# A change to a kernel

A Trainium2 kernel in raw Bass. Each change is traced through the code before it is run; then its result is given, and at the end why.

## The inputs

From the reference program:

~~~python
D_MODEL = 1024
BATCH = 1
SEQ = 512
DEPTH = 1
HEAD_DIM = 64
MIX_WIDTH = D_MODEL
RWKV_WIDTH = MIX_WIDTH // 2
FOX_WIDTH = MIX_WIDTH - RWKV_WIDTH
RWKV_HEADS = RWKV_WIDTH // HEAD_DIM
FOX_HEADS = FOX_WIDTH // HEAD_DIM
DECAY_LORA = 64
AAA_LORA = 64
GATE_LORA = 128
RWKV_IN = 3 * RWKV_WIDTH + DECAY_LORA + AAA_LORA + GATE_LORA
FOX_IN = 3 * FOX_WIDTH + FOX_HEADS
IN_WIDTH = RWKV_IN + FOX_IN
RWKV_SPLITS = [RWKV_WIDTH, 2 * RWKV_WIDTH, 3 * RWKV_WIDTH,
               3 * RWKV_WIDTH + DECAY_LORA, 3 * RWKV_WIDTH + DECAY_LORA + AAA_LORA]
FOX_SPLITS = [FOX_WIDTH, 2 * FOX_WIDTH, 3 * FOX_WIDTH]
Q_BLOCK = 128
N_EXPERTS = 32
TOP_K = 4
D_FF = D_MODEL
MOE_BLOCK = 128
SWIGLU_ALPHA = 1.702
SWIGLU_LIMIT = 7.0
RMS_EPS = 1e-5
RWKV_GN_EPS = 64e-5
kernel_name = "hymba_rwkv7_fox_moe_layer"
_drawn_inputs = setup_inputs
def setup_inputs(seed: int = 0) -> dict:
    key = jax.random.key(seed)
    ks = jax.random.split(key, 25)
    L = DEPTH
    f32 = jnp.float32
    def nrm(k, shape, scale):
        return scale * jax.random.normal(k, shape, f32)
    return {
        "x": jax.random.normal(ks[0], (BATCH, SEQ, D_MODEL), f32),
        "attn_norm_g": 1.0 + nrm(ks[1], (L, D_MODEL), 0.02),
        "w_in": nrm(ks[2], (L, D_MODEL, IN_WIDTH), D_MODEL ** -0.5),
        "rwkv_mu": jax.random.uniform(ks[3], (L, RWKV_IN), f32),
        "rwkv_w0": jax.random.uniform(ks[4], (L, RWKV_WIDTH), f32, -6.0, -0.5),
        "rwkv_w_up": nrm(ks[5], (L, DECAY_LORA, RWKV_WIDTH), 0.5 * DECAY_LORA ** -0.5),
        "rwkv_a0": nrm(ks[6], (L, RWKV_WIDTH), 0.5),
        "rwkv_a_up": nrm(ks[7], (L, AAA_LORA, RWKV_WIDTH), AAA_LORA ** -0.5),
        "rwkv_g_up": nrm(ks[8], (L, GATE_LORA, RWKV_WIDTH), GATE_LORA ** -0.5),
        "rwkv_k_k": 0.85 + nrm(ks[9], (L, RWKV_WIDTH), 0.02),
        "rwkv_k_a": 1.0 + nrm(ks[10], (L, RWKV_WIDTH), 0.02),
        "rwkv_r_k": nrm(ks[11], (L, RWKV_HEADS, HEAD_DIM), 0.1),
        "rwkv_ln_w": 1.0 + nrm(ks[12], (L, RWKV_WIDTH), 0.02),
        "rwkv_ln_b": nrm(ks[13], (L, RWKV_WIDTH), 0.01),
        "fox_f_bias": jax.random.uniform(ks[14], (L, FOX_HEADS), f32, 1.0, 4.0),
        "fox_out_g": 1.0 + nrm(ks[15], (L, FOX_WIDTH), 0.02),
        "w_out": nrm(ks[16], (L, MIX_WIDTH, D_MODEL), MIX_WIDTH ** -0.5),
        "ffn_norm_g": 1.0 + nrm(ks[17], (L, D_MODEL), 0.02),
        "router_w": nrm(ks[18], (L, D_MODEL, N_EXPERTS), D_MODEL ** -0.5),
        "router_b": nrm(ks[19], (L, N_EXPERTS), 0.01),
        "expert_w1": nrm(ks[20], (L, N_EXPERTS, D_MODEL, 2 * D_FF), D_MODEL ** -0.5),
        "expert_b1": nrm(ks[21], (L, N_EXPERTS, 2 * D_FF), 0.01),
        "expert_w2": nrm(ks[22], (L, N_EXPERTS, D_FF, D_MODEL), D_FF ** -0.5),
        "expert_b2": nrm(ks[23], (L, N_EXPERTS, D_MODEL), 0.01),
        "final_norm_g": 1.0 + nrm(ks[24], (D_MODEL,), 0.02),
    }
def setup_inputs(seed=0):
    import zlib
    import numpy as np
    out = dict(_drawn_inputs(seed))
    spreads = {}
    factors = {'rwkv_w_up': 2.772,
     'rwkv_k_k': 3.683,
     'rwkv_ln_w': 3.328,
     'rwkv_ln_b': 6.506,
     'expert_b1': 8.0,
     'expert_b2': 8.0,
     'final_norm_g': 2.852}
    for name, (base, spread) in spreads.items():
        noise = np.random.default_rng([zlib.crc32(name.encode()), seed]).standard_normal(out[name].shape)
        drawn = base * np.exp(spread * noise) if base else spread * noise
        out[name] = __import__('jax').numpy.asarray(drawn.astype(out[name].dtype))
    for name, factor in factors.items():
        out[name] = (out[name] * factor).astype(out[name].dtype)
    return out
~~~

## The kernel

This version passes the check below. Parts that the changes do not touch are left out, as marked.

~~~python
import concourse.bass as bass
from concourse import mybir
from contextlib import ExitStack
import math
def hymba_layer(nc, x, attn_norm_g, w_in, mu, w0, w_up, a0, a_up, g_up, k_k, k_a, r_k, ln_w, ln_b,
                f_bias, out_g, w_out, ffn_norm_g, router_w, router_b, w1, b1, w2, b2, final_norm_g, out):
    f32 = mybir.dt.float32
    f32r = mybir.dt.float32r
    bf16 = mybir.dt.bfloat16
    i32 = mybir.dt.int32
    u32 = mybir.dt.uint32
    ALU = mybir.AluOpType
    ACT = mybir.ActivationFunctionType
    AX = mybir.AxisListType.X
    P = 128
    T, D = x.shape[1], x.shape[2]
    TT, KT = T // P, D // P
    H, N = r_k.shape[1], r_k.shape[2]
    HW = H * N
    JT = HW // P
# ... lines 21 to 46 left out
    LOW = 4
    DB = 1 << LOW
# ... lines 49 to 57 left out
    with ctx:
        end_of = {}
        def sb(name, shape, dt=f32):
# ... lines 61 to 65 left out
        def sem(name):
            return ctx.enter_context(nc.semaphore(name))
        slots = sb("slots", [P, CH, KT, CW])
        xs = sb("xs", [P, TT, D])
        hT = sb("hT", [P, KT, T])
# ... lines 71 to 99 left out
        fo = region(slot_flat[0], 4 * T, TT * HW).rearrange("p (b c) -> p b c", b=TT)
# ... lines 101 to 117 left out
        KAR = per_chunk(*(region(m, 0, H * 2 * C).rearrange("p (h t) -> p h t", h=H) for m in (qkf, CTf)))
        BR = per_chunk(*(region(m, o, H * C).rearrange("p (h t) -> p h t", h=H) for m, o in ((qkf, 2 * H * C), (Lf, 0))))
        MV = per_chunk(region(qkf, 3 * H * C + HW, HW), region(Lf, H * C + HW, HW))
# ... lines 121 to 124 left out
        U = per_chunk(region(fv2, TT * HW + 2 * HW, HW), region(XTf, HW, HW))
# ... lines 126 to 178 left out
        def vec(nm, j=None):
            a, n = VR[nm]
            return vecT[:, a:a + n] if j is None else vecT[:, a + j:a + j + 1]
# ... lines 182 to 191 left out
        OFF = (TT - 1) * P
# ... lines 193 to 195 left out
        DW = 2 * DB * DB
        dblock = stepm[:, 0:DW].rearrange("p (f r c) -> p f r c", f=2, c=DB)
        dprod = stepm[:, OFF + 2 * P:OFF + 4 * P].rearrange("p (f x) -> p f x", f=2)
        dinv = levmask[:, 0:LOW, :].rearrange("p l c -> p (l c)").rearrange("p (f r c) -> p f r c", f=2, c=DB)
# ... lines 200 to 261 left out
        banks = ctx.enter_context(nc.psum_tensor("banks", [P, 8, 512], f32))
        bank = [banks[:, b, :] for b in range(8)]
# ... lines 264 to 305 left out
        diag_written = [sem(f"diag_written{f}") for f in range(2)]
        diag_read = [sem(f"diag_read{f}") for f in range(2)]
# ... lines 308 to 314 stand in the diff
        state_ready = sem("state_ready")
        gn_rstd_ready = sem("gn_rstd_ready")
# ... lines 317 to 381 left out
        def put(name, b):
            plan[name] = (b, uses[b])
            uses[b] += 1
        U_ORDER = [12, 13, 14, 15, 0, 1, 2, 3, 4, 5, 6, 7, 8, 9, 10, 11, 16, 17, 18, 19, 20, 21, 22, 23, 24, 25]
        L_BEHIND = [19, 21, 23, 24]
        for tt in range(TT):
            for half in range(2):
                put(("hT", tt, half), 2 * tt + half)
        put(("vec",), 0)
        nrot = 0
        def rot(name):
            nonlocal nrot
            put(name, nrot % 8)
            nrot += 1
        for m in U_ORDER:
# ... lines 397 to 412 left out
            if m in L_BEHIND:
                for g in range(2):
                    rot(("L", L_BEHIND.index(m), g))
# ... lines 416 to 423 stand in the diff
            for lv in range(LOW, LEVELS):
                st += [("P", tt, lv, hf) for tt in pair for hf in range(2)]
                st += [("XT", tt, lv, hf) for tt in pair for hf in range(2)]
                if lv < LEVELS - 1:
                    st += [("X", tt, lv, hf) for tt in pair for hf in range(2)]
            return st
        def by_halves(pair):
            return [st for f in range(2) for st in inversion(pair) if st[-1] == f]
        def prepare(tt):
            tokens = [("vt", tt), ("bt", tt), ("kt", tt)]
            masked = [("KAR", tt, g, jj) for jj in range(2) for g in range(2)] + [("BR", tt, g) for g in range(2)]
            return [("kt", tt)] if tt == 0 else tokens + masked
        def between(a, b):
            st, taken = [], 0
            for n, stage in enumerate(a):
                st.append(stage)
                while taken * len(a) < (n + 1) * len(b) and taken < len(b):
                    st.append(b[taken])
                    taken += 1
                if stage[0] == "fox":
                    st.append(("foxT", stage[1]))
            return st
        fox_stages = [("fox", i) for i in range(FOX_STEPS)]
        rwkv_stages = [("KAR", 0, g, 0) for g in range(2)] + [("fvT", JT - 1), ("fox", 0)] + [("KAR", 0, g, 1) for g in range(2)] + [("foxT", 0)] \
# ... lines 448 to 457 stand in the diff
                        ("pos", 0), ("o", 2, 0), ("h2T", 1, 0), ("h2T", 1, 1), ("o", 2, 1), ("lg", 1),
                        ("h2T", 2, 0), ("h2T", 2, 1), ("pos", 1), ("o", 3, 0), ("lg", 2), ("h2T", 3, 0),
                        ("pos", 2), ("o", 3, 1), ("x0", 0), ("h2T", 3, 1), ("lg", 3), ("x0", 1), ("x0", 2),
                        ("pos", 3), ("x0", 3)]
# ... lines 462 to 467 left out
        for st in rwkv_stages:
            kind, tt = st[0], st[1]
            if kind == "fox":
                if tt < len(units):
                    put(("S", *units[tt]), tt % 2)
# ... lines 473 to 480 stand in the diff
            elif kind in ("X0", "P", "X", "XT"):
                put(st, 2 * (tt % 2) + nth_of[tt % 2] % 2)
# ... lines 483 to 488 stand in the diff
                put(st, 6)
            elif kind in ("vt", "bt", "kt", "KAR", "BR", "MV") and tt < 3:
                put(st, 4 + nth_of["p"] % (4 if tt == 0 and kind in ("KAR", "BR") else 2))
                nth_of["p"] += 1
            elif kind not in ("Y", "x0"):
                put(st, nth_of["r"] % 6)
                nth_of["r"] += 1
        def filled(eng, *name):
            b, n = plan[name]
            eng.wait_ge(bank_full[b], n + 1)
# ... lines 499 to 520 left out
        def _(sp):
            sp.dma_start(xs[:, 0, :], x[0, 0:P, :]).then_inc(x_in[0], 16)
            sp.dma_start(g1row, attn_norm_g.to_broadcast([P, D])).then_inc(g1_in, 16)
# ... lines 524 to 531 left out
            sp.dma_start(wff[:, :, :], w_in[0, :, w_in.shape[2] - H:].rearrange("(k p) f -> p k f", p=P)).then_inc(ff_in, 16)
            at = 0
            for src in (attn_norm_g, mu, w0, a0, k_k, k_a, None, out_g, ffn_norm_g):
                v = r_k[0].rearrange("h n -> (h n)") if src is None else src[0]
                n = v.shape[0] // P
                sp.dma_start(vec_rows[at:at + n, :], v.rearrange("(j p) -> j p", p=P)).then_inc(vec_in, 16)
                at += n
# ... lines 539 to 541 left out
            sp.dma_start(lnw[:, :], ln_w.to_broadcast([P, HW])).then_inc(small_in, 16)
            sp.dma_start(lnb[:, :], ln_b.to_broadcast([P, HW])).then_inc(small_in, 16)
            sp.dma_start(rw[:, :, :], router_w[0].rearrange("(k p) e -> p k e", p=P)).then_inc(small_in, 16)
            sp.dma_start(rb[:, :], router_b.to_broadcast([P, E])).then_inc(small_in, 16)
# ... lines 546 to 549 left out
            def write_blocks(j):
                sp.wait_ge(scm_ready, j + 1)
                for k in range(ND):
                    at = slice(k * DB, (k + 1) * DB)
                    sp.dma_start(diag_in[j, k].rearrange("m r c -> r m c"), L_all[at, j, :, at]).then_inc(diag_written[j // 2], 16)
            def read_blocks(f):
                sp.wait_ge(diag_written[f], 16 * 2 * ND)
                sp.dma_start(dblock[:, f].rearrange("p r c -> p (r c)"),
                             diag_in[2 * f:2 * f + 2].rearrange("j k m r c -> (j k m) (r c)")).then_inc(diag_read[f], 16)
            def write_inverses(f):
                sp.wait_ge(diag_inverted[f], 1)
                for jj in range(2):
                    sp.dma_start(diag_out[f].rearrange("k (m j g) r c -> (k m) j g (r c)", j=2, g=2)[:, jj],
                                 dinv[jj * P // 2:(jj + 1) * P // 2, f].rearrange("p r c -> p (r c)")).then_inc(inverse_written[f], 16)
                sp.wait_ge(xt_cleared, 1)
                sp.wait_ge(inverse_written[f], 16 * 2)
                for k in range(ND):
                    at = slice(k * DB, (k + 1) * DB)
# ... lines 568 to 588 left out
            sp.dma_start(g2row, ffn_norm_g.to_broadcast([P, D])).then_inc(g2_in, 16)
# ... lines 590 to 595 left out
            for r in range(FIRST):
                sp.sem_inc(raw_loaded[r], 16)
# ... lines 598 to 654 left out
        def _(pool):
            steps = [0]
            def step(ins):
                steps[0] += 1
                ins.then_inc(pool_step, 1)
                pool.wait_ge(pool_step, steps[0])
# ... lines 661 to 667 left out
            pool.sem_inc(consts_ready, 1)
# ... lines 669 to 672 left out
            pool.sem_inc(consts_ready, 1)
            def w_in_low_part(n):
                pool.wait_ge(u_hi_ready, n + 1)
                nc.gpsimd.tensor_tensor(u_lo[n % 2][:, :, :], w_in_raw[n // 2 % 2][:, :, n % 2 * P:(n % 2 + 1) * P],
                                        u_hi[n % 2][:, :, :], ALU.subtract).then_inc(u_lo_ready, 1)
# ... lines 678 to 703 left out
            step(nc.gpsimd.tensor_tensor(levmask[:, LOW:, :], blocks[:, LOW + 1:, :], blocks[:, LOW:LEVELS, :], ALU.subtract))
            w_in_low_part(5)
            pool.sem_inc(consts_ready, 1)
# ... lines 707 to 713 left out
            step(nc.gpsimd.tensor_copy(iotaE[:, :], iotaEi[:, :]))
            step(nc.gpsimd.tensor_copy(iotaO[:, :], iotaOi[:, :]))
            step(nc.gpsimd.tensor_copy(lane[:, 0:1], tokid[:, 0:1]))
# ... lines 717 to 723 stand in the diff
            pool.sem_inc(consts_ready, 1)
            w_in_low_part(6)
            w_in_low_part(7)
            step(nc.gpsimd.memset(zrow, 0.0))
            for q, rows in enumerate((h2_rows, x_sum)):
                pool.dma_start(rows[T:T + SPARE, :], zrow).then_inc(store_done[q], 16)
            for n in range(NPOS // NS):
                pool.dma_start(slot_tokens[n * NS * E:(n + 1) * NS * E, :].rearrange("(s e) a -> s e a", e=E), zero_i)\
# ... lines 732 to 745 stand in the diff
            nc.gpsimd.memset(XT.rearrange("p q f h t -> p (f q h t)"), 0.0).then_inc(xt_cleared, 1)
            def scale_y(tt):
                def heads(ap):
# ... lines 749 to 754 left out
                step(nc.gpsimd.tensor_tensor(heads(Yc), heads(Yc), gst[:, 1, :].unsqueeze(2).to_broadcast([P, H, N]), ALU.mult))
                step(nc.gpsimd.tensor_tensor(heads(Yq), heads(V[tt % 2]),
                                             bonus[:, tt, :].unsqueeze(2).to_broadcast([P, H, N]), ALU.mult))
# ... lines 758 to 763 left out
            for st in rwkv_stages:
                kind, tt = st[0], st[1]
                if kind == "X0" or kind == "P" and st[2] < LEVELS - 1:
# ... lines 767 to 770 left out
                            filled(pool, "P", tt - 2, LEVELS - 1, hf)
                    else:
                        filled(pool, *st)
# ... lines 774 to 779 stand in the diff
                    scale_y(tt - 1)
            filled(pool, "Y", TT - 1)
            pool.wait_ge(y_ready, TT)
# ... lines 783 to 796 left out
            def gather(b, q, reused=True):
                if reused:
                    pool.wait_ge(xt_full, b)
                    pool.sem_inc(waited, 1)
                nc.gpsimd.tensor_copy(idx[:, q:q + 1], idx_all[:, bass.ds(b, 1), 0]).then_inc(idx_copied, 1)
                pool.wait_ge(idx_copied, b)
                pool.sem_inc(waited, 1)
# ... lines 804 to 806 left out
            def add_rows(i, q, b, first=False):
# ... lines 808 to 814 left out
                pool.sem_inc(waited, 1)
                pool.indirect_dma_start(x_sum, bass.IndirectOffsetOnAxis(ap=idy[:, q:q + 1], axis=0),
                                        ob[0:NS, q, :], None, compute_op=ALU.add).then_inc(store_done[q], 16)
            pool.sem_inc(idy_copied, 1)
# ... lines 819 to 830 left out
            def overflow_tokens(j, q, counted):
                nc.gpsimd.tensor_copy(ovf_col[:, q:q + 1], ovf_at[:, bass.ds(j, 1)]).then_inc(ovf_offset, 1)
                pool.wait_ge(ovf_offset, counted)
                pool.sem_inc(waited, 1)
# ... lines 835 to 839 left out
                pool.sem_inc(waited, 1)
# ... lines 841 to 855 left out
        def fox_rms(act):
            act.wait_ge(fox_ms_ready, TT)
            nc.scalar.activation(fox_rms_of[:, :, :], fox_rms_of[:, :, :], ACT.Sqrt, bias=eps[:, 0:1], scale=1.0 / N)\
                .then_inc(fox_rms_ready, 1)
# ... lines 860 to 866 stand in the diff
            steps = [0]
            def step(ins):
                steps[0] += 1
                ins.then_inc(act_step, 1)
                act.wait_ge(act_step, steps[0])
# ... lines 872 to 879 left out
            def h_high_part(tt):
                for half in range(2):
                    filled(act, "hT", tt, half)
                    nc.scalar.copy(h_hi[:, half * 4:half * 4 + 4, tt * P:(tt + 1) * P],
                                   bank[plan[("hT", tt, half)][0]].rearrange("p (k t) -> p k t", k=4)).then_inc(h_hi_ready, 1)
# ... lines 885 to 901 left out
            def v_transposed(j):
# ... lines 903 to 907 left out
                nc.scalar.copy(foxv[:, :, j * P:(j + 1) * P], bank[plan[("fvT", j)][0]][:, :].rearrange("p (t c) -> p t c", t=TT))\
                    .then_inc(free_of(("fvT", j)), 1)
            def bonus_out(j):
                filled(act, "bonus", j)
                nc.scalar.copy(bonus[:, :, 2 * j:2 * j + 2], bank[plan[("bonus", j)][0]][:, 0:2 * TT].rearrange("p (t g) -> p t g", g=2))\
# ... lines 913 to 915 left out
            for i, m in enumerate(U_ORDER):
# ... lines 917 to 919 left out
                src = bank[plan[("u", m)][0]][:, :]
# ... lines 921 to 925 left out
                elif m < 18:
                    nc.scalar.mul(fqk[:, 0, m - 14, :], src, float(N) ** -0.5).then_inc(free_of(("u", m)), 1)
# ... lines 928 to 935 left out
                if m == 13:
# ... lines 937 to 939 left out
                    act.sem_inc(lora_ready, 1)
# ... lines 941 to 946 left out
                if m == 3:
                    act.wait_ge(consts_ready, 3)
                    for j in range(JT):
                        for nm, dst, bias in (("z", decay_s, "w0"), ("a", aT, "a0")):
                            filled(act, nm, j)
                            nc.scalar.activation(dst[:, j, :], bank[plan[(nm, j)][0]][:, :], ACT.Sigmoid,
                                                 bias=vec(bias, j)).then_inc(free_of((nm, j)), 1)
                if m == 11:
                    for tt in range(TT):
                        filled(act, "g", tt)
                        nc.scalar.copy(G[:, tt, :], bank[plan[("g", tt)][0]][:, :]).then_inc(free_of(("g", tt)), 1)
# ... lines 958 to 974 left out
                if m - 1 in L_BEHIND:
                    bonus_out(L_BEHIND.index(m - 1))
# ... lines 977 to 979 left out
            def exponentials(i):
                qb, h = units[i]
                keys = (qb + 1) * P
                act.wait_ge(negmax_ready, i + 1)
                if i >= 2:
                    filled(act, "PT", *units[i - 2])
                nc.scalar.activation(fP[:, i % 2, 0:keys], bank[i % 2][:, 0:keys], ACT.Exp, bias=nmx[:, i:i + 1],
                                     accum_out=rsum[:, i:i + 1]).then_inc(free_of(("S", qb, h)), 1)
# ... lines 988 to 1000 stand in the diff
            def y_deviation(tt):
                act.wait_ge(gn_var_ready, tt + 1)
# ... lines 1003 to 1011 left out
            for st in rwkv_stages:
                kind, tt, q = st[0], st[1], st[1] % 2
                if kind == "fox":
                    fox_step(tt)
                    continue
                if kind == "foxT":
                    fox_turn(tt)
# ... lines 1019 to 1024 stand in the diff
                    move(st, four_heads(Xm[:, q], st[2]), ps)
                elif kind == "X":
# ... lines 1027 to 1033 left out
                elif kind == "o":
                    if st == ("o", TT - 1, 1):
                        filled(act, "o", TT - 1, 0)
                        act.sem_inc(hi_ready, FIRST)
# ... lines 1038 to 1055 left out
                elif kind == "h2T" and st[2] == 1:
                    move(st, hT[:, 4:8, turned_in(tt)], ps.rearrange("p (k t) -> p k t", k=4))
                    if tt == TT - 1:
                        act.wait_ge(gain_ready, 2)
                        nc.scalar.mul(h2row[:, tt, :], h2row[:, tt, :], ss[:, tt:tt + 1]).then_inc(rows_scaled, 1)
# ... lines 1061 to 1067 left out
                elif kind in ("bt", "kt"):
                    if tt == 2:
                        filled(act, "state", tt - 2)
# ... lines 1071 to 1073 left out
                elif kind == "MV":
                    move(st, MV[tt], ps)
                elif kind == "Y" and tt >= 2:
                    y_deviation(tt)
                elif kind == "yT":
                    if tt == 0:
                        act.wait_ge(ct_ready, 2 * NC * (LEVELS - LOW))
                    move(st, hT[:, 0:JT, tt * P:(tt + 1) * P], ps.rearrange("p (j t) -> p j t", j=JT))
# ... lines 1082 to 1088 left out
            def scale_rows(q, b, stores, i, n_after, src=y_banks):
                act.wait_ge(store_done[q], stores * 16)
                wait_used(act, i, n_after)
                nc.scalar.mul(ob[0:NS, q, :].rearrange("p (h f) -> p h f", h=2), src,
# ... lines 1093 to 1121 left out
            act.sem_inc(y_scaled, 1)
# ... lines 1123 to 1128 left out
            for u in range(3, UNITS):
                if u == 4:
                    act.wait_ge(gT_full, 1)
                    nc.scalar.copy(gatesT[:, :], bank[6][0:3 * E, :]).then_inc(gatesT_split, 1)
# ... lines 1133 to 1146 left out
            act.dma_start(gfin, final_norm_g.rearrange("(a d) -> a d", a=1).to_broadcast([P, D])).then_inc(gfin_in, 16)
# ... lines 1148 to 1177 left out
        def _(pe):
# ... lines 1179 to 1185 left out
            pe.sem_inc(unit_used, HI + FIRST)
# ... lines 1187 to 1197 left out
            end(nc.tensor.transpose(ps[:, 0:vrow], vec_rows[:, :], ident[0:vrow, 0:vrow]), "vec")
# ... lines 1199 to 1231 left out
            for i, m in enumerate(U_ORDER):
# ... lines 1233 to 1257 left out
                if m in L_BEHIND:
                    lower_products(L_BEHIND.index(m))
                    bonus_products(L_BEHIND.index(m))
# ... lines 1261 to 1263 left out
            def scores_of_two(i):
                qb, j = units[i][0], units[i][1] // 2
# ... lines 1266 to 1278 left out
            def transposes(i):
                qb, h = units[i]
# ... lines 1281 to 1285 left out
            def values(i):
                qb, h = units[i]
                ps = bank[3]
# ... lines 1289 to 1299 left out
            def fo_transposes(qb):
                ps = begin("foT", qb)
                pe.wait_ge(fo_ready, qb + 1)
                for j in range(JT):
                    ins = nc.tensor.transpose(ps[:, j * P:(j + 1) * P], fo[:, qb, j * P:(j + 1) * P], ident[:, :])
                end(ins, "foT", qb)
            def fox_step(i):
                if i < len(units) and i % 2 == 0:
                    scores_of_two(i)
            def fox_turn(i):
                if 1 <= i <= len(units):
# ... lines 1311 to 1318 stand in the diff
                for j in range(JT):
                    ins = nc.tensor.transpose(ps[:, j * P:(j + 1) * P], src(j), ident[:, :])
# ... lines 1321 to 1332 left out
            def first_tokens(tt):
                if tt == 0:
                    for b in range(6, 8):
                        pe.wait_ge(bank_free[b], uses[b])
                    pe.sem_inc(xt_full, 1)
# ... lines 1338 to 1342 left out
                for k in range(KT):
                    ins = nc.tensor.matmul(bank[6 + k // 4][:, (k % 4) * NS:(k % 4 + 1) * NS], h2row[:, tt, k * P:(k + 1) * P],
# ... lines 1345 to 1349 left out
            for st in rwkv_stages:
                kind, tt, q = st[0], st[1], st[1] % 2
                if kind == "fox":
                    fox_step(tt)
                    continue
                if kind == "foxT":
                    fox_turn(tt)
# ... lines 1357 to 1362 stand in the diff
                    pe.wait_ge(xt_in[st[2]], 16 * ND)
                    for n in range(4):
# ... lines 1365 to 1399 left out
                elif kind == "KAR":
                    if st[2] == 0:
                        continue
# ... lines 1403 to 1411 left out
                elif kind == "BR":
                    if st[2] == 0:
                        continue
# ... lines 1415 to 1421 left out
                elif kind == "MV":
# ... lines 1423 to 1654 left out
        def _(dve):
            steps = [0]
            def step(ins):
                steps[0] += 1
                ins.then_inc(dve_step, 1)
                dve.wait_ge(dve_step, steps[0])
            tensor_tensor, tensor_scalar = nc.vector.tensor_tensor, nc.vector.tensor_scalar
            def heads_of(ap):
                return ap.rearrange("p (h v) -> p h v", h=H)
# ... lines 1664 to 1680 left out
            def take_transposed(name, tt, half):
                filled(dve, name, tt, half)
                b = plan[(name, tt, half)][0]
                nc.vector.tensor_copy(hT[:, half * 4:half * 4 + 4, turned_in(tt)],
                                      bank[b][:, :].rearrange("p (k t) -> p k t", k=4)).then_inc(free_of((name, tt, half)), 1)
            def split_transposed(tt):
                for half in range(2):
                    dve.wait_ge(h_hi_ready, 2 * tt + half + 1)
                    k = slice(half * 4, half * 4 + 4)
                    tensor_tensor(h_lo[:, k, tt * P:(tt + 1) * P],
                                  bank[plan[("hT", tt, half)][0]].rearrange("p (k t) -> p k t", k=4),
                                  h_hi[:, k, tt * P:(tt + 1) * P], ALU.subtract).then_inc(free_of(("hT", tt, half)), 1)
                    emptied(dve, "hT", tt, half)
                    dve.sem_inc(h_lo_ready, 1)
            dve.sem_inc(lo_ready, FIRST + RAW)
# ... lines 1696 to 1701 left out
            nc.vector.tensor_copy(vecT[:, 0:vrow], bank[0][:, 0:vrow]).then_inc(free_of(("vec",)), 1)
            emptied(dve, "vec")
            step(tensor_scalar(one_minus_ka, vec("ka"), -1.0, 1.0, ALU.mult, ALU.add))
            dve.sem_inc(vec_ready, 1)
# ... lines 1706 to 1710 left out
            tensor_tensor(ff_lo[:, :, :], wff[:, :, :], ff_hi[:, :, :], ALU.subtract).then_inc(ff_split, 1)
            dve.wait_ge(consts_ready, 2)
            def mix(nth, m):
# ... lines 1714 to 1722 left out
                nc.vector.scalar_tensor_tensor(dst, dst, vec("mu", m), cur, ALU.mult, ALU.add).then_inc(mixed, 1)
                dve.wait_ge(mixed, nth + 1)
            def take_squares(j):
# ... lines 1726 to 1729 left out
                dve.sem_inc(kksum_ready, 1)
            rwkv_order = [m for m in U_ORDER if m < 14]
            for nth, m in enumerate(rwkv_order):
                mix(nth, m)
                if m == 0:
# ... lines 1735 to 1737 left out
                    tensor_scalar(fz[0], bank[plan[("ff",)][0]][0:H, :], fb[:, 0:1], None, ALU.add).then_inc(free_of(("ff",)), 1)
                    emptied(dve, "ff")
                if m == 2:
                    step(tensor_scalar(fz[2], fz[0], 0.0, None, ALU.min))
                    dve.wait_ge(ffln_ready, 1)
                    step(tensor_tensor(fz[2], fz[1], fz[2], ALU.subtract))
                    step(nc.vector.memset(fz[0], 1.0))
                    step(nc.vector.tensor_tensor_scan(cf, fz[0], fz[2], 0.0, ALU.mult, ALU.add))
                if m == 3:
                    for g in range(2):
                        step(nc.vector.tensor_copy(cb[:, g, :], cf[:, :]))
                        step(tensor_tensor(cf[:, :], cf[:, :], cb[:, g, :], ALU.subtract))
# ... lines 1750 to 1754 left out
                if m < 4 or m > 7:
                    continue
# ... lines 1757 to 1764 left out
                step(tensor_tensor(dc, dc, mid[:, j, :].unsqueeze(2).to_broadcast([P, NC, C]), ALU.subtract))
                step(tensor_tensor(dend[:, j, 0:NC - 1], dc[:, 0:NC - 1, C - 1], mid[:, j, 1:NC], ALU.add))
                tensor_tensor(ds, dc, ds, ALU.subtract).then_inc(cum_ready, 1)
                step(tensor_scalar(BK[:, j, :, 0:C], BK[:, j, :, C:2 * C], vec("kk", j), None, ALU.mult))
                tensor_tensor(AR[:, j, :, 0:C], BK[:, j, :, 0:C], BK[:, j, :, 0:C], ALU.mult).then_inc(kksq_ready, 1)
            def take_lower(j):
                dve.wait_ge(elem_done, j + 1)
                for g in range(2):
                    filled(dve, "L", j, g)
                    tensor_tensor(L_all[:, j, g::2], bank[plan[("L", j, g)][0]].rearrange("p (q t) -> p q t", q=NC),
                                  maskSC[:, 0:C].unsqueeze(1).to_broadcast([P, NC, C]),
                                  ALU.mult).then_inc(free_of(("L", j, g)), 1)
                    emptied(dve, "L", j, g)
                dve.sem_inc(scm_ready, 1)
            for j in range(JT):
# ... lines 1780 to 1791 left out
                step(tensor_scalar(a_, a_, vec("ka", j), one_minus_ka[:, j:j + 1], ALU.mult, ALU.add))
                step(tensor_tensor(K_, K_, a_, ALU.mult))
                step(nc.vector.scalar_tensor_tensor(a_, R_, vec("rk", j), K_, ALU.mult, ALU.mult))
# ... lines 1795 to 1799 left out
            def finish_fox(qb):
                dve.wait_ge(values_done, H * (qb + 1))
                u0 = qb * H
                emptied(dve, "S", qb, H - 1)
# ... lines 1804 to 1809 stand in the diff
                    dve.wait_ge(diag_written[1], 16 * 2 * ND)
                step(tensor_tensor(heads_of(fsq), f, f, ALU.mult))
                nc.vector.tensor_reduce(fox_rms_of[:, qb, :], heads_of(fsq), AX, ALU.add).then_inc(fox_ms_ready, 1)
                dve.wait_ge(fox_ms_ready, qb + 1)
            def scale_fox(qb):
                f = heads_of(fo[:, qb, :])
                if qb == 0:
                    dve.wait_ge(fox_rms_ready, 1)
                    step(nc.vector.reciprocal(fox_rms_of[:, :, :], fox_rms_of[:, :, :]))
                tensor_tensor(f, f, per_head(fox_rms_of[:, qb, :]), ALU.mult).then_inc(fo_ready, 1)
# ... lines 1820 to 1822 left out
            def fox_step(i):
                if i < len(units) and i % 2 == 0:
                    for n in (i, i + 1):
                        filled(dve, "S", *units[n])
                        nc.vector.tensor_reduce(nmx[:, n:n + 1], bank[n % 2][:, 0:(units[n][0] + 1) * P], AX, ALU.max,
                                                negate=True).then_inc(negmax_ready, 1)
            def fox_turn(i):
                if 1 <= i <= len(units):
                    filled(dve, "PT", *units[i - 1])
                    if i >= 3:
                        dve.wait_ge(values_done, i - 2)
                    keys = (units[i - 1][0] + 1) * P
                    nc.vector.tensor_copy(fPT[:, (i - 1) % 2, 0:keys], bank[2][:, 0:keys])\
# ... lines 1836 to 1843 stand in the diff
                tensor_tensor(w_lo[n % LO][:, :, :], raw[n % RAW], w_hi[n % HI][:, :, :], ALU.subtract).then_inc(lo_ready, 1)
            def set_expert(q, e):
                nc.vector.tensor_copy(sel[:, q, :].unsqueeze(2), expert_row[:, bass.ds(e, 1)].unsqueeze(1).to_broadcast([P, NS, 1]))\
                    .then_inc(sel_set, 1)
            def take_positions(tt):
                filled(dve, "pos", tt)
                ps = bank[plan[("pos", tt)][0]]
# ... lines 1851 to 1857 left out
            def take_slots(tt):
                step(nc.vector.scalar_tensor_tensor(slotm[:, tt, :], pos[:, tt, :], float(E), iotaE[:, :], ALU.mult, ALU.add))
                step(tensor_tensor(slotk[:, tt], onehot[:, tt], slotm[:, tt].unsqueeze(1).to_broadcast([P, TOPK, E]), ALU.mult))
# ... lines 1861 to 1865 left out
            def dense_gates(tt):
                step(tensor_tensor(slotk[:, tt], onehot[:, tt], gates_of[:, tt].unsqueeze(2).to_broadcast([P, TOPK, E]), ALU.mult))
                step(nc.vector.tensor_reduce(all_gates[:, tt, 0, :], slotk[:, tt].rearrange("p k e -> p e k"), AX, ALU.add))
                nc.vector.tensor_copy(all_gates[:, tt, 1:3, :], all_gates[:, tt, 0:1, :].to_broadcast([P, 2, E])).then_inc(gates_set, 1)
            def parity(ap, g):
                return ap.rearrange("p (j g) t -> p j g t", g=2)[:, :, g, :]
            def four(ap):
                return ap.rearrange("p (h t) -> p h t", h=4)
# ... lines 1874 to 1897 stand in the diff
                    if tt == len(units):
                        dve.wait_ge(l_moved, 1)
# ... lines 1900 to 1902 left out
                    continue
                ps = bank[plan[st][0]][:, :] if st in plan else None
                if kind == "XT":
# ... lines 1906 to 1912 left out
                    tensor_tensor(x, x, four(ps), ALU.subtract).then_inc(free_of(st), 1)
                elif kind == "KAR":
                    g, jj = st[2], st[3]
                    filled(dve, *st)
                    if 0 < tt < NC - 1:
                        filled(dve, "Y", tt - 1)
                    tensor_tensor(parity(KAR[tt][:, 4 * jj:4 * jj + 4, :], g), ps.rearrange("p (h t) -> p h t", h=2),
                                  maskSC[:, :].unsqueeze(1).to_broadcast([P, 2, 2 * C]), ALU.mult).then_inc(free_of(st), 1)
                    emptied(dve, *st)
                    dve.sem_inc(scores_masked, 1)
                    if st in (("KAR", 1, 0, 0), ("KAR", 2, 0, 0)):
                        y_scale(tt - 1)
                elif kind == "BR":
                    filled(dve, *st)
                    tensor_tensor(parity(BR[tt], st[2]), four(ps), maskSC[:, C:2 * C].unsqueeze(1).to_broadcast([P, 4, C]),
                                  ALU.mult).then_inc(free_of(st), 1)
                    emptied(dve, *st)
                    dve.sem_inc(scores_masked, 1)
                elif kind == "U":
                    filled(dve, *st)
                    tensor_scalar(U[tt], ps, -1.0, None, ALU.mult).then_inc(free_of(st), 1)
                elif kind == "state":
# ... lines 1935 to 1939 left out
                    for g in range(2):
                        r = slice(g * N, (g + 1) * N)
                        ins = tensor_tensor(ST[r, :, r], STt[r], dend[r, :, tt:tt + 1].to_broadcast([N, JT, N]), ALU.mult)
                    ins.then_inc(state_ready, 1)
                    step(tensor_tensor(STc, STt, dend[:, :, tt:tt + 1].to_broadcast([P, JT, N]), ALU.mult))
                elif kind == "Y":
                    filled(dve, *st)
                    y, yc, yq = heads_of(ps), heads_of(Yc), heads_of(Yq)
# ... lines 1948 to 1950 left out
                    if tt > 0:
                        filled(dve, "yT", tt - 1)
                    tensor_tensor(yc, y, per_head(mean), ALU.subtract).then_inc(free_of(st), 1)
# ... lines 1954 to 1958 left out
                elif kind == "o":
# ... lines 1960 to 1963 left out
                    if st == ("o", TT - 1, 1):
# ... lines 1965 to 1968 left out
                        dve.sem_inc(gain_ready, 1)
# ... lines 1970 to 1974 left out
                    if st == ("o", 2, 1):
                        dve.wait_ge(bias_split, 1)
                        tensor_tensor(b1r[E:2 * E, :], biasrows[E:2 * E, :], b1r[E:2 * E, :], ALU.subtract).then_inc(bias_split, 1)
# ... lines 1978 to 1981 left out
                    if st == ("o", 2, 1):
                        dve.wait_ge(b2_split, 2)
                        for half in range(2):
                            lo = b2r[E:2 * E, half * CW:(half + 1) * CW]
                            tensor_tensor(lo, b2_half[half][E:2 * E], lo, ALU.subtract).then_inc(b2_split, 1)
# ... lines 1987 to 2013 left out
            def x_low(b, first=False):
                dve.wait_ge(x_hi_ready, b + 1)
                tensor_tensor(x_lo[:, :, :].rearrange("p (b k) s -> p b k s", b=2), first_turned if first else turned,
                              x_hi[:, :, :].rearrange("p (b k) s -> p b k s", b=2), ALU.subtract).then_inc(x_lo_ready, 1)
            def act_low(b, lo=a_lo, hi=a_hi):
                dve.wait_ge(a_hi_ready, b + 1)
                tensor_tensor(lo[:, :, :].rearrange("p (b k) s -> p b k s", b=2), turned,
                              hi[:, :, :].rearrange("p (b k) s -> p b k s", b=2), ALU.subtract).then_inc(a_lo_ready, 1)
# ... lines 2022 to 2064 left out
            def overflow_tables():
# ... lines 2066 to 2076 left out
                dve.sem_inc(tables_ready, 1)
# ... lines 2078 to 2091 left out
            for u in range(2, UNITS):
                low_part_of(0, UNITS + u)
                if u == 4:
                    dve.wait_ge(gatesT_split, 1)
                    lo = gatesT[2 * E:3 * E, :]
                    tensor_tensor(lo, bank[6][2 * E:3 * E, :], lo, ALU.subtract).then_inc(gatesT_split, 1)
# ... lines 2098 to 2161 left out
    for i, (shape, dtype) in enumerate(_OUTS):
# ... lines 2163 to 2168 left out
~~~

## The check

Each version is built for the chip and then run in the instruction-level simulator with its race detector on. The run must end, and the outputs must be finite and agree with the reference within bounds. A version can fail by a data race, a semaphore race, a deadlock, NaN or inf, wrong values, a read of memory that it has not written, or a refusal by the build. The simulator fills memory that was never written with NaN and refuses most reads of bytes that still belong to an earlier tile.

## Change 1, to the kernel above

~~~diff
--- before.py
+++ after.py
@@ -308,7 +308,6 @@
         diag_inverted = [sem(f"diag_inverted{f}") for f in range(2)]
         inverse_written = [sem(f"inverse_written{f}") for f in range(2)]
         xt_cleared = sem("xt_cleared")
-        identity_set = sem("identity_set")
         l_moved = sem("l_moved")
         xt_in = [sem(f"xt_in{f}") for f in range(2)]
         ct_ready = sem("ct_ready")
@@ -416,8 +415,7 @@
                 rot(("bonus", L_BEHIND.index(m)))
         units = [(qb, h) for qb in range(TT) for h in range(H)]
         uses_before_fox = list(uses)
-        FOX_NORM = len(units) + 2
-        FOX_STEPS = FOX_NORM + TT + 1
+        FOX_STEPS = len(units) + 2
         FOX_ALONE = 4
         def inversion(pair):
             st = [("X0", tt, hf) for tt in pair for hf in range(2)]
@@ -448,10 +446,15 @@
             + [("fox", 1)] + [("BR", 0, g) for g in range(2)] + [("foxT", 1)] + [("fox", 2)] + [("vt", 0), ("bt", 0)] + [("foxT", 2)] \
             + [("fox", 3), ("foxT", 3)]
         rwkv_stages += between(fox_stages[FOX_ALONE:], by_halves((0, 1)))
-        rwkv_stages += between(inversion((2, 3)),
-                               prepare(0) + [("MV", 0), ("U", 0), ("Yfrom", 0), ("state", 0), ("Y", 0)]
-                               + prepare(1) + [("MV", 1), ("U", 1), ("yT", 0), ("Yfrom", 1), ("state", 1), ("Y", 1)]
-                               + prepare(2))
+        recurrence = between(inversion((2, 3)),
+                             prepare(0) + [("MV", 0), ("U", 0), ("Yfrom", 0), ("state", 0), ("Y", 0)]
+                             + prepare(1) + [("MV", 1), ("U", 1), ("yT", 0), ("Yfrom", 1), ("state", 1), ("Y", 1)]
+                             + prepare(2))
+        for at, st in ((2, ("frms", 0)), (15, ("fscale", 0)), (17, ("fscale", 1)), (19, ("foT", 0)), (21, ("fscale", 2)),
+                       (23, ("foT", 1)), (25, ("fscale", 3)), (27, ("foT", 2)), (30, ("foT", 3))):
+            recurrence.insert(at, st)
+        assert recurrence.index(("Y", 0)) < recurrence.index(("foT", 0)) < recurrence.index(("foT", TT - 1)) < recurrence.index(("yT", 0))
+        rwkv_stages += recurrence
         rwkv_stages += [("MV", 2)] + between(prepare(3), [("U", 2), ("Yfrom", 2), ("state", 2), ("yT", 1), ("Y", 2)])
         rwkv_stages += [("MV", 3), ("U", 3), ("o", 0, 0), ("Yfrom", 3), ("o", 0, 1), ("yT", 2), ("Y", 3),
                         ("o", 1, 0), ("h2T", 0, 0), ("h2T", 0, 1), ("o", 1, 1), ("lg", 0), ("yT", 3),
@@ -473,8 +476,6 @@
             elif kind == "foxT":
                 if 1 <= tt <= len(units):
                     put(("PT", *units[tt - 1]), 2)
-                if tt > FOX_NORM:
-                    put(("foT", tt - FOX_NORM - 1), 2)
             elif kind in ("X0", "P", "X", "XT") and tt < 2:
                 put(st, 4 + 2 * tt + nth_of[tt] % 2)
                 nth_of[tt] += 1
@@ -483,6 +484,8 @@
                 nth_of[tt % 2] += 1
             elif kind == "fvT":
                 put(st, 7)
+            elif kind == "foT":
+                put(st, 6 + tt % 2)
             elif kind == "Yfrom":
                 put(("Y", tt), 7)
             elif kind in ("U", "state", "yT"):
@@ -717,7 +720,6 @@
             step(nc.gpsimd.tensor_tensor(lane[:, 1:2], lane[:, 0:1], iotaS[:, E - 1:E], ALU.mult))
             step(nc.gpsimd.memset(dinv, 0.0))
             select(dinv, [[0, 2], [1, DB], [-1, DB]], ALU.not_equal, 1.0, 0, 0)
-            pool.sem_inc(identity_set, 1)
             step(nc.gpsimd.memset(zero_i, 0))
             step(nc.gpsimd.iota(zero_i[:, :, 0], pattern=[[0, E]], base=T, channel_multiplier=1))
             step(nc.gpsimd.tensor_copy(tok_gate[:, :, :, 0], tokid[:, :].unsqueeze(2).to_broadcast([P, TT, TOPK])))
@@ -732,14 +734,17 @@
                     .then_inc(zeros_stored, 16)
             for n in range(8, len(U_ORDER)):
                 w_in_low_part(n)
+            def substitute(f, s):
+                rest = dprod[:, f, 0:s * (DB - s)].rearrange("p (r c) -> p r c", r=s)
+                shape = [P, s, DB - s]
+                step(nc.gpsimd.tensor_tensor(rest, dblock[:, f, 0:s, s:s + 1].to_broadcast(shape),
+                                             dinv[:, f, s:s + 1, s:].to_broadcast(shape), ALU.mult))
+                step(nc.gpsimd.tensor_tensor(dinv[:, f, 0:s, s:], dinv[:, f, 0:s, s:], rest, ALU.subtract))
+                if s == 1:
+                    pool.sem_inc(diag_inverted[f], 1)
             pool.wait_ge(diag_read[0], 16)
             for s in range(DB - 1, 0, -1):
-                rest = dprod[:, 0, 0:s * (DB - s)].rearrange("p (r c) -> p r c", r=s)
-                shape = [P, s, DB - s]
-                step(nc.gpsimd.tensor_tensor(rest, dblock[:, 0, 0:s, s:s + 1].to_broadcast(shape),
-                                             dinv[:, 0, s:s + 1, s:].to_broadcast(shape), ALU.mult))
-                step(nc.gpsimd.tensor_tensor(dinv[:, 0, 0:s, s:], dinv[:, 0, 0:s, s:], rest, ALU.subtract))
-            pool.sem_inc(diag_inverted[0], 1)
+                substitute(0, s)
             pool.wait_ge(elem_done, JT)
             for tt in range(TT):
                 filled(pool, "g", tt)
@@ -774,6 +779,11 @@
                     nc.gpsimd.tensor_tensor(CT[:, tt % 2, 4 * hf:4 * hf + 4].rearrange("p (j g) t -> p j g t", g=2), L_halves[hf][:, tt],
                                             levmask[:, lv, :].unsqueeze(1).unsqueeze(1).to_broadcast([C, 2, 2, C]), ALU.mult)\
                         .then_inc(ct_ready, 1)
+                if kind == "fox" and 7 <= tt < 7 + DB // 2:
+                    if tt == 7:
+                        pool.wait_ge(diag_read[1], 16)
+                    for s in range(DB - 1 - 2 * (tt - 7), max(DB - 3 - 2 * (tt - 7), 0), -1):
+                        substitute(1, s)
                 if kind == "yT" and tt >= 2:
                     scale_y(tt)
                 if st in (("KAR", 1, 0, 0), ("KAR", 2, 0, 0)):
@@ -860,7 +870,7 @@
         def fox_out_T(act, qb):
             filled(act, "foT", qb)
             for j in range(JT):
-                ins = nc.scalar.mul(hT[:, JT + j, qb * P:(qb + 1) * P], bank[2][:, j * P:(j + 1) * P], vec("og", j))
+                ins = nc.scalar.mul(hT[:, JT + j, qb * P:(qb + 1) * P], bank[6 + qb % 2][:, j * P:(j + 1) * P], vec("og", j))
             ins.then_inc(free_of(("foT", qb)), 1)
         @block.scalar
         def _(act):
@@ -988,13 +998,9 @@
             def fox_step(i):
                 if i < len(units) and i % 2 == 0:
                     exponentials(i)
-                if i == FOX_NORM:
-                    fox_rms(act)
             def fox_turn(i):
                 if i < len(units) and i % 2 == 0:
                     exponentials(i + 1)
-                if i > FOX_NORM:
-                    fox_out_T(act, i - FOX_NORM - 1)
             def move(name, dst, src):
                 filled(act, *name)
                 nc.scalar.copy(dst, src).then_inc(free_of(name), 1)
@@ -1019,6 +1025,12 @@
                     continue
                 if kind == "fvT":
                     v_transposed(tt)
+                    continue
+                if kind == "frms":
+                    fox_rms(act)
+                    continue
+                if kind == "foT":
+                    fox_out_T(act, tt)
                     continue
                 ps = bank[plan[st][0]][:, :] if st in plan else None
                 if kind == "X0":
@@ -1311,8 +1323,6 @@
                     transposes(i - 1)
                 if 2 <= i < len(units) + 2:
                     values(i - 2)
-                if i > FOX_NORM:
-                    fo_transposes(i - FOX_NORM - 1)
             heads = [(h, h // 2, (h % 2) * N) for h in range(H)]
             def token_tile_T(st, src):
                 ps = begin(*st)
@@ -1357,6 +1367,9 @@
                     continue
                 if kind == "fvT":
                     v_transposes(tt)
+                    continue
+                if kind == "foT":
+                    fo_transposes(tt)
                     continue
                 if kind == "X0":
                     ps = begin(*st)
@@ -1804,6 +1817,8 @@
                 step(nc.vector.reciprocal(rrec[:, :], rsum[:, u0:u0 + H]))
                 f = heads_of(fo[:, qb, :])
                 tensor_tensor(f, heads_of(bank[3][:, :]), per_head(rrec[:, :]), ALU.mult).then_inc(fox_o_free, 1)
+            def fox_squares(qb):
+                f = heads_of(fo[:, qb, :])
                 dve.wait_ge(fox_o_free, qb + 1)
                 if qb == 0:
                     dve.wait_ge(l_moved, 1)
@@ -1836,8 +1851,8 @@
                         .then_inc(free_of(("PT", *units[i - 1])), 1)
                 if i > H and i % H == 1:
                     finish_fox(i // H - 1)
-                if FOX_NORM <= i < FOX_NORM + TT:
-                    scale_fox(i - FOX_NORM)
+                if i > H and i % H == 3:
+                    fox_squares(i // H - 1)
             def low_part_of(i, n):
                 wait_used(dve, i, n - LO)
                 dve.wait_ge(hi_ready, i * (2 * UNITS) + (n + 1))
@@ -1874,24 +1889,16 @@
             dve.wait_ge(consts_ready, 4)
             step(tensor_tensor(expert_row[:, :], ident[:, 0:E], ident[:, E:2 * E], ALU.add))
             tensor_tensor(rw[:, :, :], rw[:, :, :], vec("g2").unsqueeze(2).to_broadcast([P, KT, E]), ALU.mult).then_inc(rw_ready, 1)
-            def invert_blocks(part):
-                if part == 0:
-                    dve.wait_ge(identity_set, 1)
-                    dve.wait_ge(diag_read[1], 16)
-                for s in range(DB - 1 - 2 * part, max(DB - 3 - 2 * part, 0), -1):
-                    rest = dprod[:, 1, 0:s * (DB - s)].rearrange("p (r c) -> p r c", r=s)
-                    shape = [P, s, DB - s]
-                    step(tensor_tensor(rest, dblock[:, 1, 0:s, s:s + 1].to_broadcast(shape),
-                                       dinv[:, 1, s:s + 1, s:].to_broadcast(shape), ALU.mult))
-                    step(tensor_tensor(dinv[:, 1, 0:s, s:], dinv[:, 1, 0:s, s:], rest, ALU.subtract))
-                if part == DB // 2 - 1:
-                    dve.sem_inc(diag_inverted[1], 1)
             for st in rwkv_stages:
                 kind, tt, q = st[0], st[1], st[1] % 2
                 if kind == "fox":
                     fox_step(tt)
-                    if 6 <= tt < 6 + DB // 2:
-                        invert_blocks(tt - 6)
+                    continue
+                if kind == "frms":
+                    fox_squares(TT - 1)
+                    continue
+                if kind == "fscale":
+                    scale_fox(tt)
                     continue
                 if kind == "foxT":
                     fox_turn(tt)
~~~

### Trace

1. The hunks, in order.
   - Semaphore `identity_set` is removed.
   - `FOX_NORM` goes; `FOX_STEPS` becomes len(units)+2 = 34.
   - `recurrence` is built from `between(...)`. Nine stages are inserted: `("frms",0)`, four `("fscale",q)`, four `("foT",q)`. An assert is added.
   - Bank plan: the foT put on bank 2 under foxT is removed; `elif kind == "foT"` puts bank 6 + tt % 2.
   - Pool: the `identity_set` increment is dropped; `substitute(f, s)` serves both halves of dinv/dprod/dblock and increments `diag_inverted[f]` at s == 1. Half 1 runs at fox stages 7 to 14.
   - ACT: `fox_out_T` reads bank 6 + qb % 2; `fox_rms` moves to stage frms, `fox_out_T` to stage foT.
   - PE: `fo_transposes` moves to stage foT.
   - DVE: `fox_squares` is split from `finish_fox`; `scale_fox` moves to fscale; `invert_blocks` is removed.

2. `identity_set`. The removed increment was for DVE, and its only printed wait stood in the removed `invert_blocks`. Pool now both writes dinv (`step(nc.gpsimd.memset(dinv, 0.0))`, then `select`) and reads it. Each `step` waits for `pool_step`, which covers the Trainium skill's warning (GPSIMD Engine Reference) that consecutive Pool instructions do not order the Q7 cores. The body of `select` is left out. The printed use closes.

3. Half 1 by hand, DB = 16. tt = 7: s from 15 down to above 13, so 15, 14. tt = 10: s = 9, 8. tt = 14: s from 1 down to above max(-1, 0) = 0, so s = 1, and `pool.sem_inc(diag_inverted[1], 1)` follows two completed steps. All 15 values run once. For s = 15, rest is [P,15,1] of dprod; for s = 8 it is 64 elements; all fit in 128. The operands are SBUF, so Pool may use them.

4. Could half 1 come too late for its consumers? With LEVELS 7 (C = 128), `by_halves((0,1))` holds 36 stages, the first 18 of half 0. `between` over 30 fox stages takes the nineteenth when (n+1)*36 exceeds 18*30, at n+1 = 16, after fox 19. Half 1 is done at fox 14. Apart from half 1's own waits (`diag_read[1]` at fox 7 and its steps), the earlier Pool waits in the loop are for half-0 products, which need only `diag_inverted[0]`, incremented before the loop. The order of the SP calls is left out. No cycle appears in the printed lines.

5. Fox trip counts. `values(i - 2)` reaches unit 31 at i = 33, the last of 34 turns. `finish_fox` fires at 9, 17, 25, 33. `fox_squares` fires at 11, 19, 27 for qb 0, 1, 2, and frms calls `fox_squares(TT - 1)` for qb 3. Each waits `fox_o_free >= qb + 1`. ACT's `fox_rms` waits `fox_ms_ready >= 4`, fed by those four. The counts agree.

6. The recurrence list. a has 36 stages, b has 30. After a[0] one b is taken, so the list begins X0(2,0), kt 0, X0(2,1), MV 0. Insertion at 2 puts frms behind kt 0. Y 0 is b[5], taken after a[6], index 12, or 13 with frms; foT 0 is at 19. yT 0 is b[17], taken after a[20], index 38 before insertions and past 30 afterwards. The assert holds.

7. What does the bank plan do with the new kinds? Walking its branches for `("frms", 0)`: not fox, not foxT, not X0/P/X/XT, not fvT, not foT, not Yfrom, not U/state/yT, not in the vt/bt/kt/KAR/BR/MV tuple. The last branch is `elif kind not in ("Y", "x0"):` followed by `put(st, nth_of["r"] % 6)`. frms is not excluded, so it takes a bank. The chain is printed in full once the diff's lines are placed in it. Does `put` have a cost? `plan[name] = (b, uses[b])` and `uses[b] += 1`: yes, one use of bank b is counted. The four fscale stages do the same.

8. Who fills and frees that use? DVE's frms calls `fox_squares(TT - 1)`, which works on fo and fsq; ACT's calls `fox_rms`, with SBUF operands. fscale calls `scale_fox`, also SBUF. None does `end(..., "frms", 0)` or `.then_inc(free_of(("frms", 0)), 1)`. PE has no branch for either kind in the hunk; lines 1365 to 1399 and 1423 onwards are left out, but the shown DVE and ACT work puts nothing of frms in PSUM.

9. Following the phantom. Before the recurrence no stage reaches the last branch, since inversion stages there have tt < 2 and the rest have their own branches. If the counter starts at 0 (its initialisation is left out), frms takes bank 0. Each pair member has had 18 inversion stages, so X0(2,0) takes bank 0, X0(2,1) bank 1, and P(2,4,0), with nth 20, bank 0. Let X0(2,0) be use n: frms is n+1 and P(2,4,0) is n+2. `filled` does `eng.wait_ge(bank_full[b], n + 1)` with the planned number, so P(2,4,0) needs `bank_full[0]` at n+3. Real fills give n+1 after X0 and n+2 after P itself. One is missing.

10. Could a later fill of bank 0 supply it? The next use is planned behind P's release, and that release comes from the consumer stuck in `filled`. The body of `begin` is left out; if it waits for the planned number of frees, PE already stops before P(2,4,0), because no engine frees the frms use. Another start value would only move the phantom among banks 0 to 5, all reused later, and fscale adds four more.

11. foT on banks 6 and 7. foT has its own branch, PE fills through `end(ins, "foT", qb)` and ACT frees with `free_of(("foT", qb))`; `bank[6 + qb % 2]` equals the planned bank. fo lives longer in slot_flat[0]; loads into that slot are left out, so a race there stays open, and it would lie behind the stop.

12. Weighing. The moved inversion, the trip counts and the foT banks close on printed lines. The five stages without PSUM output are counted as bank uses that nothing fills or frees, on every schedule. The forecast is that the recurrence stalls near P(2,4,0) on a bank semaphore that never reaches its value: a deadlock. An unseen slot race ranks behind it.

Verdict before the run: it deadlocks (chance of passing: 4 in 100).

### Result

The version deadlocked.

~~~text
DeadlockException: Deadlock detected!
simulate(): machine quiescent with 21 timeline(s) still parked — deadlock:
  core 0 I-1099: parked on SemWait { wait: SyncWait { sync_type: semaphore, id: 100, ant_name: Some("bank_full0"), wait_mode: sem_ge_imm, wait_value: Some(29), wait_reg: None }, receive_overhead_ns: 35 }
  core 0 I-192: parked on SemWait { wait: SyncWait { sync_type: semaphore, id: 107, ant_name: Some("bank_full7"), wait_mode: sem_ge_imm, wait_value: Some(22), wait_reg: None }, receive_overhead_ns: 0 }
  core 0 I-1990: parked on SemWait { wait: SyncWait { sync_type: semaphore, id: 100, ant_name: Some("bank_full0"), wait_mode: sem_ge_imm, wait_value: Some(29), wait_reg: None }, receive_overhead_ns: 8 }
[cut]
~~~

## Trying a fix

Steps 7 to 9 found it: `frms` and `fscale` each take a bank through the last branch. Two of the printed waits want 29 on `bank_full0`, and I-192 wants 22 on `bank_full7`, likely downstream; the message is cut. The planner must exclude both kinds.

~~~diff
--- before.py
+++ after.py
@@ -494,5 +494,5 @@
                 put(st, 4 + nth_of["p"] % (4 if tt == 0 and kind in ("KAR", "BR") else 2))
                 nth_of["p"] += 1
-            elif kind not in ("Y", "x0"):
+            elif kind not in ("Y", "x0", "frms", "fscale"):
                 put(st, nth_of["r"] % 6)
                 nth_of["r"] += 1
~~~

All five uses without a fill disappear, and the rotation over banks 0 to 5 starts with a real PSUM stage again. DVE and ACT handle the new stages by name and need no planned bank for them. The foT uses keep matching fills and frees. The risk is a fault hidden behind the stop: a load into `slot_flat[0]` while `fo` is still live, or a left-out wait tied to the old order. A pass is likely. Chance of passing: 82 in 100.

The patched version passed the check.

The pass bears out that the five counted uses without a fill were the stop, though it removes them together and does not show the part of each; the patched version was not run on a chip. The patch cures the fault at the planner, adds no wait and gives up no part of the change. No second place needed mending.

## Why change 1 failed

The rule comes from the code: `put` counts a use that `filled` later demands, so each counted use needs a real fill before a later wait on that bank, and a release where a later wait counts it. Before the change the FOX norm and scale work ran inside fox and foxT stages, whose planner branches never reached the catch-all. A chip would hang too, since no instruction supplies the missing increment; the Trainium skill's page on debugging hangs lists an unsatisfiable set of semaphore waits among the usual causes.

The trace in hindsight. Step 7 decided the case, and steps 8 and 9 hold with it. The waits on `bank_full0` fit the reading that frms takes bank 0, but do not prove the counter's start. Step 9 rested on that unseen start and step 10 on the unseen body of `begin`; step 4 assumed LEVELS 7 and unseen SP order. The patched version passes with the moved block inversion, the foT banks 6 and 7 and the late fox stages unchanged, so the simulator found no fault in the doubts of steps 4 and 11. That says nothing about the chip.

To carry over. When new stage kinds join a list that a planner turns into bank uses, walk each kind through the whole branch chain, catch-all included, and check that every counted use has one fill, and one release where a later wait counts it.
